# A change to a kernel

A Trainium2 kernel in Tile. Each change is traced through the code before it is run; then its result is given, and at the end why.

## The inputs

From the reference program:

~~~python
D_MODEL = 1024
BATCH = 1
SEQ = 512
DEPTH = 1
HEAD_DIM = 64
A_HEADS = 6
A_BRANCHES = ((128, 1), (512, 4), (2048, 16))
B_HEADS = 4
B_KEY_DIM = 32
B_VAL_DIM = 64
B_GATE_RANK = 16
B_GATE_TAU = 16.0
B_CHUNK = 16
C_HEADS = 6
C_BLOCK = 256
C_TOPK = 3
C_QCHUNK = 16
REL_BUCKETS = 32
REL_MAX_DIST = 2048
D_FF = 4 * D_MODEL
EPS = 1e-6
NEG_INF = -1e30
A_WIDTH = A_HEADS * HEAD_DIM
B_QK = B_HEADS * B_KEY_DIM
B_WIDTH = B_HEADS * B_VAL_DIM
C_WIDTH = C_HEADS * HEAD_DIM
MIX_WIDTH = A_WIDTH + B_WIDTH + C_WIDTH
IN_SIZES = (A_WIDTH, A_WIDTH, A_WIDTH, B_QK, B_QK, B_WIDTH, B_WIDTH, B_GATE_RANK, C_WIDTH, C_WIDTH, C_WIDTH)
IN_WIDTH = sum(IN_SIZES)
kernel_name = "hybrid_dilated_gla_moba_block"
_drawn_inputs = setup_inputs
def setup_inputs(seed: int = 0) -> dict:
    key = jax.random.key(seed)
    ks = jax.random.split(key, 14)
    f32 = jnp.float32
    nrm = lambda k, shape, s: (jax.random.normal(k, shape, f32) * s)
    return {
        "x": nrm(ks[0], (BATCH, SEQ, D_MODEL), 1.0),
        "norm1_w": 1.0 + nrm(ks[1], (DEPTH, D_MODEL), 0.02),
        "w_in": nrm(ks[2], (DEPTH, D_MODEL, IN_WIDTH), D_MODEL ** -0.5),
        "gla_w_a2": nrm(ks[3], (DEPTH, B_GATE_RANK, B_QK), B_GATE_RANK ** -0.5),
        "gla_b_a": nrm(ks[4], (DEPTH, B_QK), 0.1),
        "gla_norm_w": 1.0 + nrm(ks[5], (DEPTH, B_WIDTH), 0.02),
        "w_out": nrm(ks[6], (DEPTH, MIX_WIDTH, D_MODEL), MIX_WIDTH ** -0.5),
        "norm2_w": 1.0 + nrm(ks[7], (DEPTH, D_MODEL), 0.02),
        "w_ff1": nrm(ks[8], (DEPTH, D_MODEL, D_FF), D_MODEL ** -0.5),
        "w_ff2": nrm(ks[9], (DEPTH, D_FF, D_MODEL), D_FF ** -0.5),
        "rel_bias": nrm(ks[10], (REL_BUCKETS, A_HEADS + C_HEADS), 0.2),
        "final_norm_w": 1.0 + nrm(ks[11], (D_MODEL,), 0.02),
    }
def setup_inputs(seed=0):
    import zlib
    import numpy as np
    out = dict(_drawn_inputs(seed))
    spreads = {}
    factors = {'norm1_w': 3.58,
     'gla_b_a': 4.015,
     'gla_norm_w': 8.0,
     'norm2_w': 10.307,
     'final_norm_w': 8.026,
     'rel_bias': 3.944}
    for name, (base, spread) in spreads.items():
        noise = np.random.default_rng([zlib.crc32(name.encode()), seed]).standard_normal(out[name].shape)
        drawn = base * np.exp(spread * noise) if base else spread * noise
        out[name] = __import__('jax').numpy.asarray(drawn.astype(out[name].dtype))
    for name, factor in factors.items():
        out[name] = (out[name] * factor).astype(out[name].dtype)
    return out
~~~

## The kernel

This version passes the check below. Parts that the changes do not touch are left out, as marked.

~~~python
# ... lines 1 to 4 stand in the diff
import concourse.tile as tile
from concourse import mybir
from concourse._compat import with_exitstack
F32 = mybir.dt.float32
F32R = mybir.dt.float32r
I32 = mybir.dt.int32
AF = mybir.ActivationFunctionType
OP = mybir.AluOpType
AX = mybir.AxisListType
S = 512
D = 1024
KT = D // 128
NT = S // 128
# ... lines 18 to 20 left out
LEVELS = (64, 32, 16, 8, 4, 2, 1)
KBS = ((2,), (1, 3), (0,))
KO = (3, 4, 0, 1, 2, 5, 6, 7)
TAU = 1.0 / 16.0
LC, LT, LW, LN, WARM = 1.0, 0.5, 1.0, 0.0, 9
# ... lines 26 to 32 stand in the diff
    def __init__(self, eng, method, args, kw):
        self.eng, self.method, self.args, self.kw = eng, method, args, kw
        self.out = args[0]
        outs = [args[0]]
        inner = [a for a in list(args[1:]) + [v for k, v in kw.items() if k != "accum_out"] if isinstance(a, bass.AP)]
        if kw.get("accum_out") is not None:
            outs.append(kw["accum_out"])
        if method == "tensor_tensor_reduce":
            outs.append(inner.pop())
        self.outs = [o.tensor.name for o in outs]
        self.ins = [a.tensor.name for a in inner] + (self.outs if "accum_op" in kw else [])
        n = 1
        for c in args[0].shape[1:]:
            n *= c
        self.mode = None
        if eng == "tensor":
            self.mode = inner[-1].shape[0] in (32, 64), args[0].shape[0] in (32, 64)
            wide, long = inner[-1].dtype == F32, max(n, 250) / 2400
            if method != "matmul":
                self.cost = 0.109
            elif wide and inner[-1].shape[0] == 32:
                self.cost = 0.0635 if args[0].shape[0] == 128 else 0.016
            elif wide:
                self.cost = 0.002 + max(n / 600 / (1 + (args[0].shape[0] == 64)), 0.21)
            elif inner[-1].shape[0] == 64:
# ... lines 58 to 60 left out
        elif eng == "scalar":
            few = sum(a.shape[-1] == 1 and n > 4 for a in inner) + ("accum_out" in kw)
            self.cost = 0.09 + n / 1200 + 0.093 * few
        elif eng == "vector":
            many = method in ("tensor_scalar", "tensor_copy") and all(a.space == bass.MemoryType.SB for a in inner)
            rate = 0.52 if many else 6.25 if method == "reciprocal" else 1.04
            if method == "tensor_reduce":
                n = 512
            self.cost = 0.075 + n * rate / 1000
            if method == "tensor_tensor_scan":
                self.cost = 1.13
            elif method == "copy_predicated":
                self.cost = 0.58 if args[0].shape[-1] == 1 else 0.33
            elif any(a.shape[-1] == 1 and n > 4 for a in inner) or method == "scalar_tensor_tensor":
                self.cost += 0.055
        elif eng == "gpsimd":
            self.cost = 0.15 + n * (0.9 if method == "memset" else 2.1) / 1000
        if method == "dma_start":
# ... lines 79 to 84 stand in the diff
    def __getattr__(self, method):
        return lambda *args, **kw: Op(self.name, method, args, kw)
class Any:
    def __init__(self, *ops, late=None):
        self.ops = ops
        self.late = late or {}
# ... lines 91 to 98 stand in the diff
        self.free = {k: [0.0] * n for k, n in resources.items()}
        self.streams = []
# ... lines 101 to 116 stand in the diff
            self.mode = op.mode
        self.clock[op.eng] = end
        if op.method == "dma_start":
            if "accum_op" in op.kw:
                self.clock["dma"] = max(self.clock["dma"], end + 1.0) + op.size / op.rate
                end = self.clock["dma"] + 3.0
            elif op.eng == "gpsimd":
                end += 3.0 + op.size / 80e3
            else:
                self.clock["dge"] = max(self.clock["dge"], t) + 0.47
                self.clock["dma"] = max(self.clock["dma"], self.clock["dge"] + 0.65) + op.size / op.rate
# ... lines 128 to 133 stand in the diff
            return self.start(o, st["at"]) + o.cost + st["item"].late.get(o.eng, 0.0)
        return min(st["item"].ops, key=end) if isinstance(st["item"], Any) else st["item"]
    def run(self):
        while self.streams:
            cand, moved = None, False
            for st in list(self.streams):
# ... lines 140 to 146 stand in the diff
                            self.streams.remove(st)
                            break
                    it = st["item"]
                    if isinstance(it, tuple):
                        kind, key = it
                        if kind == "prio":
                            st["prio"] = key
                        elif kind == "delay":
                            st["at"] += key
                        elif kind == "wait":
                            if key not in self.done:
                                break
                            st["at"] = max(st["at"], self.done[key])
                        else:
                            if not self.free[key]:
                                break
                            t = min(self.free[key])
                            self.free[key].remove(t)
                            st["at"] = max(st["at"], t)
                        st["sent"], st["item"] = st["at"], None
                        continue
# ... lines 168 to 175 stand in the diff
                    continue
                if self.streams:
                    raise RuntimeError("streams wait for ever")
                return
            t, _, _, st, o = cand
            end = 0.0
            for x in o if isinstance(o, list) else [o]:
                end = max(end, self.issue(x, t))
# ... lines 184 to 190 stand in the diff
    sp = ctx.enter_context(tc.tile_pool(name="sp", bufs=1))
    dr = ctx.enter_context(tc.tile_pool(name="dr", bufs=1, space=bass.MemoryType.DRAM))
# ... lines 193 to 203 stand in the diff
        return sp.tile(list(shape), F32, name=name, tag="small_" + "_".join(map(str, shape)), bufs=16 if shape[1] <= 2 else 3)
    def bank(tag, name):
        return ps.tile([128, 512], F32, name=name, tag=tag, bufs=BANKS[tag])
    def f32(ap):
        return ap.bitcast(F32)
    def copy(out, src):
        return Any(ACT.activation(out, src, AF.Copy), DVE.tensor_copy(out, src), late=dict(vector=late["copy"]))
    def tt(out, a, b, op, dve=None):
        return Any(DVE.tensor_tensor(out, a, b, op=op), POOL.tensor_tensor(out, a, b, op=op),
                   late=dict(vector=late["tt"] if dve is None else dve))
# ... lines 214 to 220 left out
    rstd = consts.tile([128, NT], F32)
    nrstd = consts.tile([128, NT], F32)
# ... lines 223 to 228 left out
    oneh = [slot("oneh", F32R, (128, 320)) for _ in range(2)]
    alT = slot("alT", F32R, (128, 512))
    xT = [slot("xT") for _ in range(KT)]
# ... lines 232 to 234 left out
    xh = [slot("xh", F32R) for _ in range(KT)]
    xl = [slot("xl", F32R) for _ in range(KT)]
# ... lines 237 to 241 left out
    def piece(key, src, n=1024):
        pieces.append((key, src, n))
    def fetch():
        for key, src, n in pieces:
# ... lines 246 to 261 left out
            raw = raws[key] = big("wraw")
            yield SP.dma_start(raw[:, :n], src)
            fire(("raw", key))
    def parts(key, src, n=1024):
# ... lines 266 to 290 left out
    def cut():
        for key, src, n in pieces:
# ... lines 293 to 301 left out
            yield ("wait", ("raw", key))
# ... lines 303 to 504 left out
        for _ in range(2):
# ... lines 506 to 541 left out
        yield DVE.tensor_tensor(t, y, y, op=OP.mult)
        yield DVE.scalar_tensor_tensor(t, t, -0.5, m, op0=OP.mult, op1=OP.mult)
        yield DVE.scalar_tensor_tensor(y, t, 1.5, y, op0=OP.add, op1=OP.mult)
    def rsqrt(y, m, t):
        yield ACT.activation(y, m, AF.Ln)
        yield ACT.activation(y, y, AF.Exp, scale=-0.5)
# ... lines 548 to 560 left out
        yield POOL.dma_start(gw, bass.AP(tensor=gw_d.tensor, offset=gw_d.offset, ap=[[0, 128], [1, 256]]))
# ... lines 562 to 589 left out
        yield PE.matmul(rps, ones, diag, start=True, stop=True)
# ... lines 591 to 610 left out
    st = {}
# ... lines 612 to 651 left out
        yield DVE.tensor_tensor(ml[m], src, f32(mh[m]), op=OP.subtract)
# ... lines 653 to 668 left out
        yield DVE.tensor_tensor(f, s, lo_, op=OP.add)
# ... lines 670 to 677 left out
    def first():
        for k in range(KT):
# ... lines 680 to 682 left out
            for i, (xx, ww) in enumerate(((xh[k], wh), (xl[k], wh), (xh[k], wl))):
                if i:
                    yield ("wait", (("xl", k), ("w", ("0", k)))[i - 1])
                kw = dict(start=(k == 0 and i == 0), stop=(k == KT - 1 and i == 2))
# ... lines 687 to 692 left out
    def gla():
# ... lines 694 to 713 left out
        yield PE.matmul(zps, wa2s, alT, start=True, stop=True)
        ab = slot("ab")
        la = slot("la")
        yield ACT.activation(ab, zps, AF.Abs, bias=bav)
        yield DVE.tensor_scalar(la, zps, bav, 0.0, op0=OP.add, op1=OP.min)
# ... lines 719 to 721 left out
        yield DVE.tensor_tensor(kB, acc_k, R, op=OP.mult)
# ... lines 723 to 726 left out
        yield ACT.activation(ab, ab, AF.Exp, scale=-1.0)
        yield ACT.activation(ab, ab, AF.Ln, bias=1.0)
        yield DVE.tensor_tensor(la, la, ab, op=OP.subtract)
        b = slot("b")
        yield DVE.tensor_tensor_scan(b, smask, la, 0.0, op0=OP.mult, op1=OP.add)
        fire("b")
        attn = [slot(f"attn{h}", shape=(128, NB, 128)) for h in range(4)]
        lev = {}
# ... lines 735 to 738 left out
        for l0 in range(0, len(LEVELS), 2):
            pair = list(enumerate(LEVELS))[l0:l0 + 2]
            for li, _ in pair:
                yield ("wait", ("lev", li))
# ... lines 743 to 746 left out
            ops = []
# ... lines 748 to 765 left out
            for i, (li, L) in enumerate(pair):
# ... lines 767 to 769 left out
                for h, r in enumerate(("s", "s", "pt", "pt")):
                    o4 = attn[h].rearrange("p n (m l) -> p n m l", l=2 * L)[:, :, :, L:]
                    if L >= 32:
                        for j in range(m):
                            rows, own = (slice(r0, r0 + L) for r0 in (2 * L * j, 64 * i + L * j))
                            yield ACT.activation(o4[rows, :, j], lp[h][own, :NB * L].rearrange("p (n l) -> p n l", n=NB), AF.Copy)
                        if li == pair[-1][0]:
# ... lines 777 to 780 left out
                    if li == pair[-1][0]:
# ... lines 782 to 784 left out
        eq, dv, smk = st["gla"]
        oB = [slot(f"oB{i}", shape=(128, 2, 256)) for i in range(2)]
        ops, op_ = [], []
        for i in range(2):
            yield ("take", "pt")
            op_.append(bank("pt", "op"))
        for n in range(NB):
            o = op_[n // 2][:, n % 2 * 256:n % 2 * 256 + 256]
            vb = vB[n // 2][:, n % 2, :]
            if n:
                ops.append(PE.matmul(o, eq[:, n * 128:(n + 1) * 128], smk[n - 1], start=True, stop=False, skip_group_check=True))
            ops.extend(PE.matmul(o[:, h * 64:(h + 1) * 64], attn[h][:, n, :], vb[:, h * 64:(h + 1) * 64],
                                 start=(n == 0 and h == 0), stop=h == 3, skip_group_check=True) for h in range(4))
        yield ops
        for i in range(2):
            yield DVE.tensor_tensor(oB[i].rearrange("p t c -> p (t c)"), op_[i], dv[i].rearrange("p t c -> p (t c)"), op=OP.add)
            give("pt")
# ... lines 802 to 812 left out
            yield DVE.tensor_tensor(oB[i], oB[i], G[i], op=OP.mult)
        for f in range(2):
            r = "pt"
            yield ("take", r)
            yp = bank(r, "yp")
# ... lines 818 to 823 stand in the diff
            m = S // (2 * L)
            e = slot("e")
            kq = slot("kq")
            bv, ev, kv, qv, kqv = (x.rearrange("p (m l) -> p m l", l=2 * L) for x in (b, e, kB, qB, kq))
            ref = bv[:, :, L - 1:L].to_broadcast([128, m, L])
# ... lines 829 to 833 left out
            lev[li] = kq
            fire(("lev", li))
    def carry(b, kB, qB):
# ... lines 837 to 840 left out
        yield ACT.activation(ek, ek, AF.Exp, scale=TAU)
        yield DVE.tensor_tensor(ek, kB, ek, op=OP.mult)
# ... lines 843 to 845 left out
        yield ACT.activation(eq, b, AF.Exp, scale=TAU)
        yield DVE.tensor_tensor(eq, qB, eq, op=OP.mult)
        qk = slot("qk")
        yield DVE.tensor_tensor(qk, qB, kB, op=OP.mult)
        yield ("take", "g")
        ktp = bank("g", "ktp")
# ... lines 852 to 859 left out
        dv = [slot("dv", shape=(128, 2, 256)) for _ in range(2)]
# ... lines 861 to 868 left out
        ups = [bank("g", "up"), bank("o", "up")]
# ... lines 870 to 872 left out
        s01, m01, s2m2 = (slot(x, shape=(128, 2, 256)) for x in ("s01", "m01", "s2m2"))
# ... lines 874 to 879 left out
                give("go"[n - 1])
            yield DVE.tensor_tensor(smk[n], sn[n], bmask, op=OP.mult)
        st["gla"] = (eq, dv, smk)
        fire("carry")
    def attention():
# ... lines 885 to 890 stand in the diff
                yield SP.dma_start(nb[e], bass.AP(tensor=tab.tensor, offset=tab.offset + (2 * p + e) * 640, ap=[[1, 128], [1, 512]]))
            yield ("wait", ("qk", p))
            (qh, ql), (kh, kl) = st[p]
            P = []
            A2 = slot("P2", shape=(128, 2, 256))
# ... lines 896 to 928 stand in the diff
            if p == 5:
                give("w")
                fire("scores")
            for kbs in KBS:
                for e in range(2):
                    spawn(turn(P[e], kbs, (p, e)), 0)
    turns = []
    def turn(P, kbs, key):
        for qb in range(min(kbs), NB):
            yield ("wait", (*key, qb))
        yield ("take", "pt")
        pt = bank("pt", "ptp")
        n = 0
        off = {}
        ops = []
        for kb in kbs:
            off[kb] = n
            for qb in range(kb, NB):
                ops.append(PE.transpose(pt[:, n:n + 128], P[qb][:, kb * 128:(kb + 1) * 128], flip))
                n += 128
        yield ops
        if key[0] == 5:
            turns.append(key)
            if len(turns) == 6:
                fire("turns")
        spawn(turned(pt, n, off, kbs, key), 1)
    def values():
        for ps_ in ((0, 1), (2, 3), (4,), (5,)):
            for p in ps_:
                yield ("wait", ("v", p // 3, NT - 1))
                for kbs in KBS:
                    for e in range(2):
                        yield ("wait", ("th", p, e, kbs))
            pos = []
            for r in "og"[:len(ps_)]:
                yield ("take", r)
                pos.append(bank(r, "po"))
            ops = []
            for p, po in zip(ps_, pos):
                for kbs in KBS:
                    th = [st.pop(("th", p, e, kbs))[0] for e in range(2)]
                    n = 0
                    for kb in kbs:
                        w_ = slice(n, n + 512 - 128 * kb)
                        n = w_.stop
                        for e in range(2):
                            rows = slice(64 * e, 64 * e + 64)
                            v = vS[p // 3, kb][:, p % 3 * 128 + 64 * e:p % 3 * 128 + 64 * e + 64]
# ... lines 977 to 982 stand in the diff
        mn, z, rz = (small(x, (128, 1)) for x in ("mn", "z", "rz"))
        yield DVE.tensor_tensor_reduce(P, s, nb, 1.0, 3e38, OP.add, OP.min, mn)
        if last:
            give(last)
        yield ACT.activation(P, P, AF.Exp, bias=mn, scale=-1.0, accum_out=z)
        yield DVE.reciprocal(rz, z)
        yield Any(DVE.tensor_scalar(P, P, rz, None, op0=OP.mult), ACT.activation(P, P, AF.Copy, scale=rz),
                  late=dict(vector=LN))
        fire(key)
    def turned(pt, n, off, kbs, key):
        th = slot("th")
        yield Any(ACT.activation(th[:, :n], pt[:, :n], AF.Copy), DVE.tensor_copy(th[:, :n], pt[:, :n]),
                  late=dict(vector=late["copy"]))
        give("pt")
        st["th", *key, kbs] = (th, off)
        fire(("th", *key, kbs))
    def dense(acc, w, ah, al, first, last, ks=range(8), cols=slice(0, 512), k0=0):
        wh, wl = w
        ks = list(ks)
        for i, k in enumerate(ks):
            w_ = slice((k0 + i) * 128, (k0 + i + 1) * 128)
            yield [PE.matmul(acc, ww[:, w_], xx[:, cols], start=(first and i + j == 0),
                             stop=(last and i == len(ks) - 1 and j == 2))
                   for j, (ww, xx) in enumerate(((wh, ah[k]), (wh, al[k]), (wl, ah[k])))]
    def v_out(n, q, acc):
        b_, targets = next((p[1], p[3]) for p in PRODUCTS if p[0] == n)
# ... lines 1009 to 1020 left out
        elif n == 5:
            give("og"[q])
# ... lines 1023 to 1036 left out
        gates.extend(tuple(slot(x, shape=(128, 2, 256)) for x in ("sg", "rg")) for _ in range(2))
# ... lines 1038 to 1040 left out
        for n, b_, first_, _ in PRODUCTS:
# ... lines 1042 to 1085 left out
        st[p] = [(q2[:, 0], q2[:, 1])]
# ... lines 1087 to 1091 left out
        yield DVE.tensor_tensor(tk, acc, R, op=OP.mult)
# ... lines 1093 to 1113 left out
        yield ACT.activation(y, sg, AF.Ln, bias=1.0)
        yield ACT.activation(y, y, AF.Exp, scale=-1.0)
        yield DVE.scalar_tensor_tensor(d, sg, 1.0, y, op0=OP.add, op1=OP.mult)
        yield DVE.scalar_tensor_tensor(d, d, -2.0, y, op0=OP.add, op1=OP.mult)
        yield DVE.tensor_tensor(rg, d, rg, op=OP.mult)
# ... lines 1119 to 1123 left out
    def new(name, dt=F32):
# ... lines 1125 to 1144 left out
    def inv_rms(t, last=False):
# ... lines 1146 to 1154 left out
        yield DVE.scalar_tensor_tensor(tmp, y, y, m, op0=OP.mult, op1=OP.mult)
# ... lines 1156 to 1169 left out
        yield DVE.tensor_tensor(x3[t, half], x3[t, half], acc, op=OP.subtract if n in (2, 4) else OP.add)
# ... lines 1171 to 1176 left out
    def y_out(t, half, y):
# ... lines 1178 to 1185 left out
        pt = bank(r, "yps")
# ... lines 1187 to 1203 left out
    def split(hi, lo, src):
        yield ACT.activation(hi, src, AF.Copy)
        yield DVE.tensor_tensor(lo, src, f32(hi), op=OP.subtract)
    def subtract(a, b, c):
        yield DVE.tensor_tensor(a, b, c, op=OP.subtract)
    def y_parts():
        spare = []
        def parts_of(n, src):
            if n == 6 or n == 4:
                yield ("take", "big")
                pair = [big("yp", F32R, (128, 4, 256))]
# ... lines 1215 to 1217 left out
                pair = [[t[:, 0:2], t[:, 2:4]] for t in pair]
            else:
                pair = [[new("yp", F32R) for _ in range(2)] for _ in range(2)]
# ... lines 1221 to 1247 left out
    def out_proj():
        bk = {}
        def part(n, q, ms):
            b_ = {1: "Y", 3: "Z", 5: "Z"}.get(n, "X")
# ... lines 1252 to 1310 left out
    def h_out(c, n, q, bk):
        u = (1, c)
        b_ = {0: "X", 1: "Y", 3: "Z", 5: "Z"}.get(n, "X")
# ... lines 1314 to 1329 left out
        else:
            m = {1: 0, 2: 5, 4: 3}[n]
            yield ("wait", ("part", c, m, q))
# ... lines 1333 to 1339 left out
        yield Any(ACT.activation(h, h, AF.Square), DVE.tensor_tensor(h, h, h, op=OP.mult), late=dict(vector=1.0))
# ... lines 1341 to 1394 left out
    def add(c, i, q, acc):
        n, b_, _, targets = PRODUCTS[i]
# ... lines 1397 to 1439 left out
        yield ACT.activation(xw, xw, AF.Copy, scale=y)
# ... lines 1441 to 1447 left out
        yield SP.dma_start(fw, bass.AP(tensor=fw_d.tensor, offset=fw_d.offset, ap=[[0, 128], [1, 1024]]))
        yield ACT.activation(fw, fw, AF.Copy, scale=-0.5)
        fire("fw")
    def ffn():
        def unit(u):
# ... lines 1453 to 1457 left out
            for o, (n, b_, first_, _) in enumerate(PRODUCTS):
                for q in range(2):
# ... lines 1460 to 1462 left out
                    else:
                        yield ("wait", ("read", u, b_, q))
# ... lines 1465 to 1467 left out
                    for ip in range(2):
# ... lines 1469 to 1472 left out
                        for i in range(2):
                            begin, end = first_ and ip == 0 and i == 0, ip == 1 and i == 1
                            ops = []
                            if layer == 1:
                                for f in range(2):
                                    ws = slice(i * 512 + (2 * q + f) * 128, i * 512 + (2 * q + f) * 128 + 128)
                                    for j, (ww, yy) in enumerate(((wh, ah), (wh, al), (wl, ah))):
                                        ops.append(PE.matmul(acc[:, f * 256:f * 256 + 256], ww[:, ws], yy[:, i],
                                                             start=begin and f + j == 0, stop=end and j == 2, skip_group_check=True))
                            else:
                                ws = slice(i * 512, i * 512 + 512)
                                ts = slice(q * 128, q * 128 + 128)
                                for j, (aa, ww) in enumerate(((ah, wh), (al, wh), (ah, wl))):
                                    ops.append(PE.matmul(acc, aa[:, i, ts], ww[:, ws], start=begin and j == 0, stop=end and j == 2,
                                                         skip_group_check=True))
                            if not halves:
                                yield ops
                        if q:
                            give_w()
                            if layer == 2:
                                give("part")
                    if halves:
                        yield ("take", "mm")
                        nb = bank("mm", "f2X")
                        spawn(last_add(q, acc, slice(0, 256), None), -1)
                        for cols in (slice(0, 256), slice(256, 512)):
                            if cols.start:
                                yield ("wait", "begun")
                            to = acc if cols.start else nb
                            for ip in range(2):
                                ah, al = A[c, n, ip]
                                wh, wl = loaded[u, n, ip]
                                yield [PE.matmul(to[:, cols], aa[:, i, ts], ww[:, i * 512 + cols.start:i * 512 + cols.stop],
                                                 start=(not cols.start and ip + i + j == 0), stop=(ip + i == 2 and j == 2),
                                                 skip_group_check=True)
                                       for i in range(2) for j, (aa, ww) in enumerate(((ah, wh), (al, wh), (ah, wl)))]
                            spawn(last_add(q, to, cols, cols.start > 0), -1)
                    elif layer == 1:
                        spawn(h_out(c, n, q, bk), 0)
                    else:
                        spawn(add(c, o, q, acc), -1 if u == units[-1] and n == 6 else 0)
        for u in units:
            if u == units[-1]:
                for _ in range(6):
                    give("part")
# ... lines 1518 to 1527 stand in the diff
    for k in range(KT):
# ... lines 1529 to 1539 stand in the diff
    def start():
# ... lines 1541 to 1547 stand in the diff
        for z in (rb, stat[:, :256], *oneh, alT):
            yield POOL.memset(z if z.dtype == F32 else f32(z), 0.0)
        yield DVE.tensor_scalar(nw2, nw[:, 1], -0.5, None, op0=OP.mult)
        yield DVE.tensor_scalar(nnw, nw[:, 0], -1.0, None, op0=OP.mult)
        yield ("take", "mm")
        warm = bank("mm", "warm")
        for _ in range(WARM):
# ... lines 1555 to 1563 left out
        spawn(scaled_x(k), 2)
    spawn(x_sums(), 0.9)
    spawn(fetch_x3(), 3)
    spawn(main(), 9)
    spawn(gla(), 1)
# ... lines 1569 to 1574 stand in the diff
    large = np.minimum(16 + (logv * np.float32(16)).astype(np.int32), 31)
    return np.where(n < 16, n, large)
def _constants():
    d = 511 - np.arange(640)
    oh = np.zeros((96, 640), np.float32)
    oh[_bucket(d), np.arange(640)] = -1.0
    cnt = ((d >= 0) & (d <= 128)).astype(np.int32) + ((d >= 0) & (d % 4 == 0)) + ((d >= 0) & (d % 16 == 0))
    oh[32] = np.where(cnt > 0, -np.log(np.maximum(cnt, 1)), BIG)
    oh[33] = np.where(d >= 0, 0.0, BIG)
    hi = (oh[32].view(np.int32) & -4096).view(np.float32)
    oh[34], oh[32], oh[64:] = oh[32] - hi, hi, oh[:32]
    ind = np.zeros((2, 12), np.float32)
    ind[0, :6] = 1.0
    ind[1, 6:] = 1.0
    cst = np.zeros((128, 1028), np.float32)
    cst[:, :128] = np.eye(128)
    cst[:, 128:256] = np.eye(128)[::-1]
    p = np.arange(128)
    cst[:, 256:512] = p[:, None] // 32 == np.arange(256)[None, :] // 64
    cst[:, 512:1024] = np.arange(512)[None, :] % 128 != 0
    cst[p, 1024 + p // 32] = 1.0
    lm = np.zeros((128, len(LEVELS), 64), np.int32)
    for li, L in enumerate(LEVELS):
        i = np.array([x for x in range(128) if x // L % 2 == 1])
        j = np.arange(128)
        lm[:, li, :] = (j[:, None] // L % 2 == 0) & (j[:, None] // (2 * L) == i[None, :] // (2 * L))
    return oh, ind, cst, lm
def kernel(x, norm1_w, w_in, gla_w_a2, gla_b_a, gla_norm_w, w_out, norm2_w, w_ff1, w_ff2, rel_bias, final_norm_w):
    import concourse.bacc as _bacc
    from concourse.bass_utils import run_bass_kernel_spmd as _run
    a = [np.asarray(t) for t in (x, norm1_w, w_in, gla_w_a2, gla_b_a, gla_norm_w, w_out, norm2_w, w_ff1, w_ff2,
# ... lines 1606 to 1609 left out
    aq, ak, av, bq, bk, bv, br, ba, cq, ck, cv = np.split(
        wi, [384, 768, 1152, 1280, 1408, 1664, 1920, 1936, 2320, 2704], axis=1)
    def kt(w):
        return w.reshape(w.shape[0] // 128, 128, w.shape[1])
    w0 = kt(np.concatenate([bv, ba, bq, bk], axis=1))
    wv = np.stack([kt(np.concatenate([v, br[:, i * 128:(i + 1) * 128]], axis=1)).reshape(4, 2, 128, 512)
                   .transpose(0, 2, 1, 3).reshape(4, 128, 1024) for i, v in enumerate((av, cv))])
    def cols(w):
        m = w.shape[1] // 128
        return w.reshape(-1, 128, m, 128).transpose(2, 1, 0, 3)
    q_ = np.concatenate([cols(aq), cols(cq)])
    k_ = np.concatenate([cols(ak), cols(ck)])
    wqk = np.stack([q_, k_], axis=1).reshape(12, 128, 1024)
    wo = w_out[0].reshape(8, 128, 1024)[list(KO)].reshape(2, 2, 2, 128, 2, 512).transpose(0, 4, 1, 3, 2, 5).reshape(2, 2, 2, 128, 1024)
    w1 = w_ff1[0].reshape(2, 2, 2, 128, NC, 2, 512).transpose(4, 0, 5, 1, 3, 2, 6).reshape(NC, 2, 2, 2, 128, 1024)
    w2 = w_ff2[0].reshape(NC, 2, 2, 2, 128, 2, 512).transpose(0, 1, 5, 2, 4, 3, 6).reshape(NC, 2, 2, 2, 128, 1024)
    nw = np.stack([n.reshape(8, 128).T for n in (norm1_w, norm2_w)], axis=1)
# ... lines 1627 to 1640 stand in the diff
~~~

## The check

Each version is built for the chip and then run in the instruction-level simulator with its race detector on. The run must end, and the outputs must be finite and agree with the reference within bounds. A version can fail by a data race, a semaphore race, a deadlock, NaN or inf, wrong values, a read of memory that it has not written, or a refusal by the build. The simulator fills memory that was never written with NaN and refuses most reads of bytes that still belong to an earlier tile. Tile gives a tile its slot at its first write; tiles of one tag take their slots in the order in which the code first writes them, while other ready work may be reordered; a deadlock over slots is found when the kernel is built.

## Change 1, to the kernel above

~~~diff
--- before.py
+++ after.py
@@ -1,4 +1,5 @@
 import math
+import random
 from contextlib import ExitStack
 import numpy as np
 import concourse.bass as bass
@@ -26,7 +27,12 @@
 SWITCH = 0.2
 BIGS, SLOTS, WPAIRS = 25, 52, 5
 NC = 4
+SEED, BIAS, RESERVE = 85, 0.3, 5
+PAIRS, VPOS = 3, 4
 O_ORDER = (0, 1, 3, 5, 2, 4, 6)
+SCORES = {0: ((3, 2, 0, 1),), 1: ((3, 2, 0, 1),), 2: ((3, 2, 0, 1),), 3: ((3,), (2, 0, 1)), 4: ((3,), (2, 0, 1)), 5: ((3,), (2, 0), (1,))}
+SHARED = {(p, 0): 2 for p in range(6)}
+HOMES = {0: {3: ('s', 's'), 2: ('o', 'g'), 1: ('pt', 'pt')}, 1: {3: ('s', 's'), 2: ('o', 'g'), 1: ('pt', 'pt')}, 2: {3: ('s', 's'), 2: ('o', 'g'), 1: ('pt', 'pt')}, 3: {3: ('s', 's'), 2: ('s', 's'), 1: ('o', 'g')}, 4: {3: ('s', 's'), 2: ('s', 's'), 1: ('o', 'g')}, 5: {3: ('s', 's'), 2: ('s', 's'), 1: ('s', 's')}}
 PRODUCTS = ((0, "X", True, ((0, 0),)), (1, "Y", True, ((0, 0),)), (3, "Z", True, ((1, 1),)), (5, "Z", False, ((0, 1),)),
             (2, "X", False, ((0, 1),)), (4, "X", False, ((1, 1),)), (6, "X", False, ((1, 0),)))
 class Op:
@@ -79,6 +85,8 @@
             self.cost = 0.9 if "accum_op" in kw else 0.06
             self.rate = 170e3 if "accum_op" in kw else 320e3
             self.size = 4 * n * args[0].shape[0]
+class Counted(Exception):
+    pass
 class Engine:
     def __init__(self, name):
         self.name = name
@@ -91,8 +99,12 @@
 PE, ACT, DVE, POOL, SP = (Engine(n) for n in ("tensor", "scalar", "vector", "gpsimd", "sync"))
 class Plan:
     LAT = 0.12
-    def __init__(self, nc, resources):
+    def __init__(self, nc, resources, uses=None):
         self.nc = nc
+        self.uses, self.count, self.key, self.left = uses, {}, {}, {}
+        self.slots, self.current, self.top = [0.0] * SLOTS, None, dict(key=(), slots=0, kids=0)
+        self.rng = random.Random(SEED)
+        self.reserve, self.owed = RESERVE, 24
         self.clock = dict(tensor=0.0, scalar=0.0, vector=0.0, gpsimd=0.0, sync=0.0, dge=0.0, dma=0.0)
         self.ready = {}
         self.done = {}
@@ -101,16 +113,40 @@
         self.now = 0.0
         self.mode = None
     def spawn(self, gen, prio=0):
-        self.streams.append(dict(gen=gen, prio=prio, item=None, at=self.now, sent=None, n=len(self.streams)))
+        by = self.current or self.top
+        by["kids"] += 1
+        self.streams.append(dict(gen=gen, prio=prio, item=None, at=self.now, sent=None, n=len(self.streams), slots=0, kids=0,
+                                 key=(*by["key"], by["kids"]), bias=self.rng.uniform(0, BIAS) if self.now < 180.0 else 0.0))
+    def own(self, name):
+        by = self.current or self.top
+        by["slots"] += 1
+        self.key[name] = by["key"], by["slots"], name.split("_")[0]
     def fire(self, key, t=None):
         self.done[key] = self.now if t is None else t
     def give(self, res):
         self.free[res].append(self.now)
     def start(self, op, at):
-        return max([self.clock[op.eng], at] + [self.ready.get(n, 0.0) for n in op.ins])
+        t = max([self.clock[op.eng], at] + [self.ready.get(n, 0.0) for n in op.ins])
+        if self.uses is not None:
+            new = len({n for n in op.outs + op.ins if n in self.key and n not in self.left})
+            if new:
+                if op.outs[0].startswith(("nb", "P0", "P1", "P2", "th")):
+                    new += self.reserve
+                elif op.outs[0].startswith(("h_", "Ah", "Al", "s_")):
+                    new += max(0, self.owed)
+                t = max(t, sorted(self.slots)[new - 1]) if new <= len(self.slots) else math.inf
+        return t
     def issue(self, op, at):
-        getattr(getattr(self.nc, op.eng), op.method)(*op.args, **op.kw)
+        if self.nc is not None:
+            getattr(getattr(self.nc, op.eng), op.method)(*op.args, **op.kw)
         t = self.start(op, at)
+        held = {n for n in op.outs + op.ins if n in self.key}
+        for n in held:
+            self.count[self.key[n]] = self.count.get(self.key[n], 0) + 1
+            if self.uses is not None and n not in self.left:
+                self.slots.remove(min(self.slots))
+                self.owed -= n.startswith(("yp", "ys"))
+                self.left[n] = self.uses.get(self.key[n]) or max(v for k, v in self.uses.items() if k[2] == self.key[n][2])
         end = t + op.cost
         if op.mode:
             end += SWITCH * (self.mode not in (None, op.mode))
@@ -128,6 +164,10 @@
                 end = self.clock["dma"] + 2.0
         for n in op.outs:
             self.ready[n] = max(self.ready.get(n, 0.0), end + self.LAT)
+        for n in held if self.uses is not None else ():
+            self.left[n] -= 1
+            if self.left[n] == 0:
+                self.slots.append(end + self.LAT)
         return end
     def best(self, st):
         def end(o):
@@ -140,7 +180,7 @@
                 while True:
                     if st["item"] is None:
                         try:
-                            moved = True
+                            moved, self.current = True, st
                             self.now = st["sent"] if st["sent"] is not None else st["at"]
                             st["item"] = st["gen"].send(st["sent"])
                         except StopIteration:
@@ -168,8 +208,8 @@
                     o = self.best(st)
                     first = o[0] if isinstance(o, list) else o
                     t = max(self.start(x, st["at"]) for x in (o if isinstance(o, list) else [o]))
-                    if cand is None or (t, st["prio"], st["n"]) < cand[:3]:
-                        cand = (t, st["prio"], st["n"], st, o)
+                    if t < math.inf and (cand is None or (t, st["prio"] + st["bias"], st["n"]) < cand[:3]):
+                        cand = (t, st["prio"] + st["bias"], st["n"], st, o)
                     break
             if cand is None:
                 if moved:
@@ -184,7 +224,7 @@
             st["item"], st["sent"] = None, end
 @with_exitstack
 def hybrid_block_kernel(ctx: ExitStack, tc: tile.TileContext, xT_d, x_d, w0_d, wv_d, wqk_d, wo_d, w1_d, w2_d,
-                        nw_d, ba_d, wa2_d, gw_d, fw_d, rb_d, oh_d, cst_d, lm_d, out_d):
+                        nw_d, ba_d, wa2_d, gw_d, fw_d, rb_d, oh_d, cst_d, lm_d, out_d, uses=None, emit=True):
     nc = tc.nc
     consts = ctx.enter_context(tc.tile_pool(name="consts", bufs=1))
     wp = ctx.enter_context(tc.tile_pool(name="wp", bufs=BIGS))
@@ -193,11 +233,13 @@
     ps = ctx.enter_context(tc.tile_pool(name="ps", bufs=2, space=bass.MemoryType.PSUM))
     ctx.enter_context(tc.manual_schedule())
     BANKS = dict(mm=2, s=2, pt=2, o=1, g=1)
-    plan = Plan(nc, dict(BANKS, raw=3, rawv=5, rawo=8, w=WPAIRS, big=BIGS, raw2=3, part=5, lev=4, xp=2))
+    plan = Plan(nc if emit else None, dict(BANKS, raw=3, rawv=5, rawo=8, w=WPAIRS, big=BIGS, raw2=3, part=5, lev=4, xp=2, pair=PAIRS), uses)
     spawn, fire, give = plan.spawn, plan.fire, plan.give
     late = dict(copy=LC, tt=LT)
     def slot(name, dt=F32, shape=(128, 512)):
-        return sp.tile(list(shape), dt, name=name, tag="slot", bufs=SLOTS)
+        t = sp.tile(list(shape), dt, name=name, tag="slot", bufs=SLOTS)
+        plan.own(t.tensor.name)
+        return t
     def big(name, dt=F32, shape=(128, 1024)):
         return wp.tile(list(shape), dt, name=name, tag="big", bufs=BIGS)
     def small(name, shape):
@@ -818,6 +860,9 @@
             yield [PE.transpose(yp[:, t * 128:(t + 1) * 128], oB[t // 2][:, t % 2, f * 128:(f + 1) * 128], ident)
                    for t in range(NT)]
             spawn(mix_out(3 + f, yp, r), 1)
+        yield ("wait", ("v", 0, NT - 1))
+        yield ("wait", ("v", 1, NT - 1))
+        plan.reserve = 0
     def levels(b, kB, qB, lev):
         for li, L in enumerate(LEVELS):
             yield ("take", "lev")
@@ -885,6 +930,7 @@
         yield ("wait", "tab")
         yield ("wait", "attn")
         for p in range(6):
+            yield ("take", "pair")
             nb = []
             for e in range(2):
                 nb.append(slot("nb"))
@@ -896,33 +942,32 @@
             for e in range(2):
                 A0, A1 = slot("P0"), slot("P1")
                 P.append([A1[:, 384:512], A2[:, e], A1[:, 0:384], A0[:, 0:512]])
-            for qbs in ((3, ), (2, 0, 1)) if p in (1, 2, 3, 4) else ((3,), (2, 0), (1,)):
-                apart = len(qbs) > 1 and 1 in qbs
-                sps, sps1 = [], []
-                for e in range(2):
-                    yield ("take", "s")
-                    sps.append(bank("s", "sps"))
-                    if apart:
-                        yield ("take", "og"[e])
-                        sps1.append(bank("og"[e], "sps"))
-                ops, at, n0 = [], {}, 0
+            for qbs in SCORES[p]:
+                sps, last = {}, {}
+                for qb in qbs:
+                    last[SHARED.get((p, qb), qb)] = qb
+                for b_ in last:
+                    for e, r in enumerate(HOMES[p][b_]):
+                        yield ("take", r)
+                        sps[b_, e] = bank(r, "sps")
+                ops, at = [], {}
                 for qb in qbs:
                     n = 128 * (qb + 1)
                     qs = slice(qb * 128, (qb + 1) * 128)
+                    b_ = SHARED.get((p, qb), qb)
+                    n0 = 0 if qb == b_ else 128 * (b_ + 1)
                     for e in range(2):
-                        at[qb, e] = sps1[e][:, :n] if apart and qb == 1 else sps[e][:, n0:n0 + n]
+                        at[qb, e] = sps[b_, e][:, n0:n0 + n]
                     for j, (qq, kk) in enumerate(((qh, kh), (ql, kh), (qh, kl))):
                         for e in range(2):
                             rows = slice(64 * e, 64 * e + 64)
                             ops.append(PE.matmul(at[qb, e], qq[rows, qs], kk[rows, :n], start=(j == 0), stop=(j == 2),
                                                  skip_group_check=True))
-                    if not (apart and qb == 1):
-                        n0 += n
                 yield ops
-                last = [x for x in qbs if not (apart and x == 1)][-1]
                 for qb in qbs:
+                    b_ = SHARED.get((p, qb), qb)
                     for e in range(2):
-                        free = "og"[e] if apart and qb == 1 else "s" if qb == last else None
+                        free = HOMES[p][b_][e] if qb == last[b_] else None
                         spawn(softmax(P[e][qb], at[qb, e], nb[e][:, 384 - 128 * qb:512], (p, e, qb), free), 1)
             give("big")
             give("big")
@@ -977,6 +1022,8 @@
                             ops.append(PE.matmul(po[rows, 128 * kb:], v, th[e][:, w_], start=(kb == 2), stop=(kb == 0),
                                                  skip_group_check=True))
             yield ops
+            for p in ps_:
+                give("pair")
             for p, po, r in zip(ps_, pos, "og"):
                 spawn(mix_out(p if p < 3 else p + 2, po, r), 1)
     def softmax(P, s, nb, key, last):
@@ -1518,10 +1565,10 @@
             yield from unit(u)
     def main():
         yield from first()
-        for p in range(2):
+        for p in range(VPOS):
             yield from qk_proj(p)
         yield from v_proj()
-        for p in range(2, 6):
+        for p in range(VPOS, 6):
             yield from qk_proj(p)
         yield from out_proj()
         yield from ffn()
@@ -1529,11 +1576,11 @@
         piece(("0", k), w0_d[k], 528)
         if k < KT - 1:
             piece(("x", k + 1), xT_d[k + 1])
-    for p in range(2):
+    for p in range(VPOS):
         for i in range(2):
             piece(("qk", p, i), wqk_d[2 * p + i])
     piece("v", None)
-    for p in range(2, 6):
+    for p in range(VPOS, 6):
         for i in range(2):
             piece(("qk", p, i), wqk_d[2 * p + i])
     piece("o", None)
@@ -1541,7 +1588,8 @@
         yield ACT.dma_start(nw, nw_d)
         yield SP.dma_start(xT[0], xT_d[0])
         fire(("x", 0))
-        nc.scalar.preload_act_table_set("natural_log_exp_and_others")
+        if emit:
+            nc.scalar.preload_act_table_set("natural_log_exp_and_others")
         plan.clock["scalar"] += 1.3
         yield DVE.memset(ones, 1.0)
         yield DVE.memset(eps, EPS)
@@ -1569,6 +1617,8 @@
     spawn(attention(), 0)
     spawn(values(), 0)
     plan.run()
+    if not emit:
+        raise Counted(plan)
 def _bucket(n):
     n = np.maximum(n, 0)
     logv = np.log(np.maximum(n, 1).astype(np.float32) / 16).astype(np.float32) / np.float32(math.log(2048 / 16))
@@ -1627,14 +1677,19 @@
     ins = dict(xT=x[0].T.reshape(8, 128, 512), x=x[0], w0=w0, wv=wv, wqk=wqk, wo=wo, w1=w1, w2=w2, nw=nw,
                ba=gla_b_a.reshape(128, 1), wa2=np.concatenate([gla_w_a2[0]] * 3), gw=gla_norm_w.reshape(1, 256), fw=final_norm_w.reshape(1, 1024),
                rb=np.concatenate([rel_bias, ind, ind[:1], np.zeros((29, 12), np.float32), rel_bias]), oh=oh, cst=cst, lm=lm)
-    nc = _bacc.Bacc("TRN2", target_bir_lowering=False, num_devices=1)
-    arrays, args = {}, []
-    for name, arr in ins.items():
-        arr = np.ascontiguousarray(arr)
-        arrays[f"in_{name}"] = arr
-        args.append(nc.dram_tensor(f"in_{name}", arr.shape, mybir.dt.from_np(arr.dtype), kind="ExternalInput").ap())
-    args.append(nc.dram_tensor("out_0", (512, 1024), F32, kind="ExternalOutput").ap())
-    with tile.TileContext(nc) as tc:
-        hybrid_block_kernel(tc, *args)
+    arrays, uses = {}, None
+    for emit in (False, True):
+        nc = _bacc.Bacc("TRN2", target_bir_lowering=False, num_devices=1)
+        args = []
+        for name, arr in ins.items():
+            arr = np.ascontiguousarray(arr)
+            arrays[f"in_{name}"] = arr
+            args.append(nc.dram_tensor(f"in_{name}", arr.shape, mybir.dt.from_np(arr.dtype), kind="ExternalInput").ap())
+        args.append(nc.dram_tensor("out_0", (512, 1024), F32, kind="ExternalOutput").ap())
+        try:
+            with tile.TileContext(nc) as tc:
+                hybrid_block_kernel(tc, *args, uses=uses, emit=emit)
+        except Counted as e:
+            uses = e.args[0].count
     r = _run(nc, [arrays], core_ids=[0])
     return np.ascontiguousarray(r.results[0]["out_0"]).reshape(1, 512, 1024)
~~~

### Trace

1. The diff, hunk by hunk.
- Imports `random`, and adds `SEED, BIAS, RESERVE`, `PAIRS, VPOS = 3, 4`, and the tables `SCORES`, `SHARED`, `HOMES`, which name PSUM tags s, o, g, pt.
- `Counted`: an exception that carries the plan.
- `Plan.__init__`, `spawn`, `own`: a stream key, a slot key per tile name, a random bias on priority.
- `start`, `issue`: a model of the 52 slots of tag "slot"; nothing is emitted when `nc` is None.
- `run`: sets `current`, skips candidates at infinity, adds the bias to the priority.
- Kernel signature: `uses`, `emit`; resource `pair=3`; `slot` registers its tile.
- `gla`: two waits at its end, then `plan.reserve = 0`.
- `attention`: takes "pair"; scores use banks from `HOMES`, offsets from `SHARED`.
- `values`: gives "pair". `main` and the pieces: v moves after four qk projections.
- `start()`: the table preload only when emitting. `Counted` is raised at the end. `kernel` builds twice.

2. Two builds. With `emit=False`, `Plan` gets `nc=None`, and `issue` guards its one emitting line with `if self.nc is not None`. The printed direct call, `nc.scalar.preload_act_table_set`, is guarded by `if emit`. DRAM tensors are declared on a fresh `_bacc.Bacc` for each pass, so names do not clash. `raise Counted(plan)` leaves the `with` block as an exception and `except Counted as e` picks up `e.args[0].count`. The second pass has `emit=True`, raises nothing, and `nc`, `arrays` afterwards are those of the real build. Direct calls in left-out lines cannot be checked.

3. Are keys equal in both passes? A stream key is `(*by["key"], by["kids"])`, counted per parent, and a tile key is that plus a counter per stream. On the printed lines neither depends on global order. The name part drops what follows the first underscore. If a shared list is filled by different streams in the two passes, `self.uses.get(...) or max(...)` supplies a count. Too low a count adds a slot to the model early, too high a count never; neither touches the emitted dependencies. Closed as to data.

4. Slot model. `self.slots` starts with 52 zeros, equal to `SLOTS`. At an op's first use of a name, `self.slots.remove(min(self.slots))` takes one; at its last counted use the end time returns. `new` counts outputs and inputs not in `left`, so a first write by an op with one new output needs one slot. P and th tiles need 5 more while `reserve` is 5; h, Ah, Al, s need `owed`, up to 24, more. Can a list with more new tiles than slots underflow? The printed lists are PE ops whose outputs are PSUM banks; those names are not in `key`. Their SBUF inputs were written before, so `new` is 0. Closed.

5. Can all candidates be infinite? Then `cand is None`, and without movement "streams wait for ever". P tiles need 6 free slots until gla ends. Three pairs hold at most 2 nb plus 3 P tiles each, 15, plus th. gla's tail waits on ("v", 0/1, 3), and v comes from main after `qk_proj(3)`. main does not wait on a P tile in the printed lines. While gla runs its tiles leave the model as uses run out. The sum over left-out tiles cannot be formed; the printed lines show no cycle.

6. "pair". attention takes for p=0, 1, 2 and stops at p=3. values gives two after group (0,1), which waits for ("v", 0, 3) and all th of p=0, 1. Those th come from `turn` streams of pairs that have already begun. After that p=3 and p=4 go; group (2,3) gives two more and p=5 goes. The wait in (2,3) needs p=3, which is already admitted. No cycle. Does v need attention(3)? main makes qk 0..3 first, whose bigs are partly returned by `give("big")` of p=0..2; attention(3) is not needed on a printed line.

7. Piece order. The qk pieces for p=0..3, then "v", then 4 and 5, match `main`: both loops use `VPOS`. Sequential fetching and consumption agree. Closed.

8. Score offsets. For p=0, qbs=(3,2,0,1): `last` = {3:3, 2:0, 1:1}. Banks: s,s; o,g; pt,pt. qb=3 uses columns 0:512, qb=2 0:384, qb=0 has `n0 = 128*3 = 384`, so 384:512, and qb=1 0:256. For p=3: first (3,) in s,s; then (2,0,1) with 2 and 0 in s,s and 1 in o,g. For p=5: (3,), (2,0), (1,), all s. Every qb from 0 to 3 occurs once for each p, and each lies inside 512 columns.

9. `start=(j == 0)` for qb=0 in the bank of qb=2. The Trainium skill's PSUM page says a first matmul clears the written bits of the whole bank on its quadrants, not data. In `ops`, qb=2's three j steps come before qb=0's, so qb=2 is finished when its bits go. e=0 and e=1 use separate banks and both write all 128 query partitions. TensorE's matmuls complete in program order by the PSUM page. Closed.

10. Giving a shared bank. `free = HOMES[p][b_][e] if qb == last[b_]` gives the bank in the softmax of qb=0, after its `tensor_tensor_reduce`. The stream for qb=2 reads the same bank. Previously equal priorities left the earlier stream first. Now `st["prio"] + st["bias"]` lets qb=0 go first. Does that permit reuse too early? All softmax streams start at the same time, so the next DVE candidate is often qb=2 at the DVE clock. A new taker's PE write must be issued before that read. For p=3 and 4 the next user of s is attention itself, priority 0 plus bias, and it needs both s banks. If both qb=0 streams precede a qb=2 stream, attention's time could tie with DVE's and win. Then the new bank's first write would precede the old tile's last read in code order, possibly a slot cycle, which would be found at build.

11. Size of that window. The PE must be free no later than the DVE clock; main's products keep it loaded in lists of several matmuls, and other priority streams compete. `random.Random(SEED)` makes the order fixed. Whether the tie occurs depends on clocks over left-out lines. The suspicion stays open, as a possible D and not a certain one. Data cannot be corrupted silently: Tile's slot release waits for all accessors.

12. Two pt banks. attention for p=0..2 now takes pt twice after s,s,o,g; gla takes pt twice for `op_`. Each could hold one and wait for the other for ever. This requires pts to become free one at a time while both wait. gla gives its level banks in the order s, s, pt, pt, and its later code takes pt again. If attention has s,s,o,g by the first pt give, a split is conceivable; when "attn" fires and what carry holds lie in left-out lines. carry itself takes only g and o, and printed lines show no s or pt there. The case would stop already in the counting pass with `RuntimeError`. Open, possible.

13. o and g against values and v. values takes "o" then "g", attention takes s,s,o,g: one order for o and g in both, and values needs nothing after them. Its `yield ops` waits for inputs already fired. Closed.

14. New operands. No op has a new dtype, engine or memory; score reads remain one PSUM input for DVE plus an SBUF nb. P's views are unchanged, and each is written by its softmax before its transpose, through `("wait", (*key, qb))`. PSUM still totals 2+2+2+1+1 = 8 banks. No SBUF pool grows.

15. Weighing. No wrong offset, unwritten read or illegal operand was found. The riskiest new access is the write into a bank whose qb=2 reader may be behind qb=0 under the bias; Tile orders the memory, so only a deadlock remains possible (steps 10 and 12). The schedule is fixed by one seed, and neither cycle follows from the printed lines. The forecast is a pass, with deadlock as the main alternative.

Verdict before the run: it passes the check (chance of passing: 69 in 100).

### Result

The version passed the check. It also gave the right result on a Trainium2 chip.

## Why change 1 passed

A near version deadlocked:

~~~text
DeadlockException: Deadlock detected!
Tile y_1324 (needed by I-1412, InstActivation from kernel.py::115) is waiting for a slot of tag 'slot' of pool 'sp' (bufs=52); all of that tag's slots are held by P0_1171, P0_1173, P1_1172, P1_1174, P2_1170, R_98, Rn8_99, attn0_636, attn1_637, attn2_638, attn3_639, cst_80, dv_1131, dv_1132, eq_875, kend_1120, misc_82, nb_1205, nb_1232, nb_1378, nb_1380, rg_687, rg_689, sg_686, sg_688, th_1329, th_1334, vB0_117, vB1_118, v_1012, v_1082, v_1318, v_720, v_823, v_956, v_986, xh_101, xh_102, xh_103, xh_104, xh_105, xh_106, xh_107, xh_108, xl_109, xl_110, xl_111, xl_112, xl_113, xl_114, xl_115, xl_1 [cut]
[cut]
~~~

From that version to this one (the hunks that bear on the fault; 7 others are left out):

~~~diff
--- before.py
+++ after.py
@@ -27,8 +28,10 @@
 BIGS, SLOTS, WPAIRS = 25, 52, 5
 NC = 4
+SEED, BIAS, RESERVE = 85, 0.3, 5
+PAIRS, VPOS = 3, 4
 O_ORDER = (0, 1, 3, 5, 2, 4, 6)
-SCORES = {0: ((3, 2, 0, 1),), 1: ((3, 2, 0, 1),), 2: ((3,), (2, 0, 1)), 3: ((3,), (2, 0, 1)), 4: ((3,), (2, 0, 1)), 5: ((3,), (2, 0), (1,))}
+SCORES = {0: ((3, 2, 0, 1),), 1: ((3, 2, 0, 1),), 2: ((3, 2, 0, 1),), 3: ((3,), (2, 0, 1)), 4: ((3,), (2, 0, 1)), 5: ((3,), (2, 0), (1,))}
 SHARED = {(p, 0): 2 for p in range(6)}
-HOMES = {0: {3: ('s', 's'), 2: ('o', 'g'), 1: ('pt', 'pt')}, 1: {3: ('s', 's'), 2: ('o', 'g'), 1: ('pt', 'pt')}, 2: {3: ('s', 's'), 2: ('s', 's'), 1: ('o', 'g')}, 3: {3: ('s', 's'), 2: ('s', 's'), 1: ('o', 'g')}, 4: {3: ('s', 's'), 2: ('s', 's'), 1: ('o', 'g')}, 5: {3: ('s', 's'), 2: ('s', 's'), 1: ('s', 's')}}
+HOMES = {0: {3: ('s', 's'), 2: ('o', 'g'), 1: ('pt', 'pt')}, 1: {3: ('s', 's'), 2: ('o', 'g'), 1: ('pt', 'pt')}, 2: {3: ('s', 's'), 2: ('o', 'g'), 1: ('pt', 'pt')}, 3: {3: ('s', 's'), 2: ('s', 's'), 1: ('o', 'g')}, 4: {3: ('s', 's'), 2: ('s', 's'), 1: ('o', 'g')}, 5: {3: ('s', 's'), 2: ('s', 's'), 1: ('s', 's')}}
 PRODUCTS = ((0, "X", True, ((0, 0),)), (1, "Y", True, ((0, 0),)), (3, "Z", True, ((1, 1),)), (5, "Z", False, ((0, 1),)),
             (2, "X", False, ((0, 1),)), (4, "X", False, ((1, 1),)), (6, "X", False, ((1, 0),)))
@@ -95,6 +100,10 @@
 class Plan:
     LAT = 0.12
-    def __init__(self, nc, resources):
+    def __init__(self, nc, resources, uses=None):
         self.nc = nc
+        self.uses, self.count, self.key, self.left = uses, {}, {}, {}
+        self.slots, self.current, self.top = [0.0] * SLOTS, None, dict(key=(), slots=0, kids=0)
+        self.rng = random.Random(SEED)
+        self.reserve, self.owed = RESERVE, 24
         self.clock = dict(tensor=0.0, scalar=0.0, vector=0.0, gpsimd=0.0, sync=0.0, dge=0.0, dma=0.0)
         self.ready = {}
@@ -105,5 +114,12 @@
         self.mode = None
     def spawn(self, gen, prio=0):
-        self.streams.append(dict(gen=gen, prio=prio, item=None, at=self.now, sent=None, n=len(self.streams)))
+        by = self.current or self.top
+        by["kids"] += 1
+        self.streams.append(dict(gen=gen, prio=prio, item=None, at=self.now, sent=None, n=len(self.streams), slots=0, kids=0,
+                                 key=(*by["key"], by["kids"]), bias=self.rng.uniform(0, BIAS) if self.now < 180.0 else 0.0))
+    def own(self, name):
+        by = self.current or self.top
+        by["slots"] += 1
+        self.key[name] = by["key"], by["slots"], name.split("_")[0]
     def fire(self, key, t=None):
         self.done[key] = self.now if t is None else t
@@ -111,8 +127,25 @@
         self.free[res].append(self.now)
     def start(self, op, at):
-        return max([self.clock[op.eng], at] + [self.ready.get(n, 0.0) for n in op.ins])
+        t = max([self.clock[op.eng], at] + [self.ready.get(n, 0.0) for n in op.ins])
+        if self.uses is not None:
+            new = len({n for n in op.outs + op.ins if n in self.key and n not in self.left})
+            if new:
+                if op.outs[0].startswith(("nb", "P0", "P1", "P2", "th")):
+                    new += self.reserve
+                elif op.outs[0].startswith(("h_", "Ah", "Al", "s_")):
+                    new += max(0, self.owed)
+                t = max(t, sorted(self.slots)[new - 1]) if new <= len(self.slots) else math.inf
+        return t
     def issue(self, op, at):
-        getattr(getattr(self.nc, op.eng), op.method)(*op.args, **op.kw)
+        if self.nc is not None:
+            getattr(getattr(self.nc, op.eng), op.method)(*op.args, **op.kw)
         t = self.start(op, at)
+        held = {n for n in op.outs + op.ins if n in self.key}
+        for n in held:
+            self.count[self.key[n]] = self.count.get(self.key[n], 0) + 1
+            if self.uses is not None and n not in self.left:
+                self.slots.remove(min(self.slots))
+                self.owed -= n.startswith(("yp", "ys"))
+                self.left[n] = self.uses.get(self.key[n]) or max(v for k, v in self.uses.items() if k[2] == self.key[n][2])
         end = t + op.cost
         if op.mode:
@@ -132,4 +165,8 @@
         for n in op.outs:
             self.ready[n] = max(self.ready.get(n, 0.0), end + self.LAT)
+        for n in held if self.uses is not None else ():
+            self.left[n] -= 1
+            if self.left[n] == 0:
+                self.slots.append(end + self.LAT)
         return end
     def best(self, st):
@@ -172,6 +209,6 @@
                     first = o[0] if isinstance(o, list) else o
                     t = max(self.start(x, st["at"]) for x in (o if isinstance(o, list) else [o]))
-                    if cand is None or (t, st["prio"], st["n"]) < cand[:3]:
-                        cand = (t, st["prio"], st["n"], st, o)
+                    if t < math.inf and (cand is None or (t, st["prio"] + st["bias"], st["n"]) < cand[:3]):
+                        cand = (t, st["prio"] + st["bias"], st["n"], st, o)
                     break
             if cand is None:
@@ -197,9 +234,11 @@
     ctx.enter_context(tc.manual_schedule())
     BANKS = dict(mm=2, s=2, pt=2, o=1, g=1)
-    plan = Plan(nc, dict(BANKS, raw=3, rawv=5, rawo=8, w=WPAIRS, big=BIGS, raw2=3, part=5, lev=4, xp=2))
+    plan = Plan(nc if emit else None, dict(BANKS, raw=3, rawv=5, rawo=8, w=WPAIRS, big=BIGS, raw2=3, part=5, lev=4, xp=2, pair=PAIRS), uses)
     spawn, fire, give = plan.spawn, plan.fire, plan.give
     late = dict(copy=LC, tt=LT)
     def slot(name, dt=F32, shape=(128, 512)):
-        return sp.tile(list(shape), dt, name=name, tag="slot", bufs=SLOTS)
+        t = sp.tile(list(shape), dt, name=name, tag="slot", bufs=SLOTS)
+        plan.own(t.tensor.name)
+        return t
     def big(name, dt=F32, shape=(128, 1024)):
         return wp.tile(list(shape), dt, name=name, tag="big", bufs=BIGS)
@@ -822,4 +861,7 @@
                    for t in range(NT)]
             spawn(mix_out(3 + f, yp, r), 1)
+        yield ("wait", ("v", 0, NT - 1))
+        yield ("wait", ("v", 1, NT - 1))
+        plan.reserve = 0
     def levels(b, kB, qB, lev):
         for li, L in enumerate(LEVELS):
@@ -889,4 +931,5 @@
         yield ("wait", "attn")
         for p in range(6):
+            yield ("take", "pair")
             nb = []
             for e in range(2):
@@ -980,4 +1023,6 @@
                                                  skip_group_check=True))
             yield ops
+            for p in ps_:
+                give("pair")
             for p, po, r in zip(ps_, pos, "og"):
                 spawn(mix_out(p if p < 3 else p + 2, po, r), 1)
@@ -1572,4 +1618,6 @@
     spawn(values(), 0)
     plan.run()
+    if not emit:
+        raise Counted(plan)
 def _bucket(n):
     n = np.maximum(n, 0)
@@ -1630,13 +1678,18 @@
                ba=gla_b_a.reshape(128, 1), wa2=np.concatenate([gla_w_a2[0]] * 3), gw=gla_norm_w.reshape(1, 256), fw=final_norm_w.reshape(1, 1024),
                rb=np.concatenate([rel_bias, ind, ind[:1], np.zeros((29, 12), np.float32), rel_bias]), oh=oh, cst=cst, lm=lm)
-    nc = _bacc.Bacc("TRN2", target_bir_lowering=False, num_devices=1)
-    arrays, args = {}, []
-    for name, arr in ins.items():
-        arr = np.ascontiguousarray(arr)
-        arrays[f"in_{name}"] = arr
-        args.append(nc.dram_tensor(f"in_{name}", arr.shape, mybir.dt.from_np(arr.dtype), kind="ExternalInput").ap())
-    args.append(nc.dram_tensor("out_0", (512, 1024), F32, kind="ExternalOutput").ap())
-    with tile.TileContext(nc) as tc:
-        hybrid_block_kernel(tc, *args)
+    arrays, uses = {}, None
+    for emit in (False, True):
+        nc = _bacc.Bacc("TRN2", target_bir_lowering=False, num_devices=1)
+        args = []
+        for name, arr in ins.items():
+            arr = np.ascontiguousarray(arr)
+            arrays[f"in_{name}"] = arr
+            args.append(nc.dram_tensor(f"in_{name}", arr.shape, mybir.dt.from_np(arr.dtype), kind="ExternalInput").ap())
+        args.append(nc.dram_tensor("out_0", (512, 1024), F32, kind="ExternalOutput").ap())
+        try:
+            with tile.TileContext(nc) as tc:
+                hybrid_block_kernel(tc, *args, uses=uses, emit=emit)
+        except Counted as e:
+            uses = e.args[0].count
     r = _run(nc, [arrays], core_ids=[0])
     return np.ascontiguousarray(r.results[0]["out_0"]).reshape(1, 512, 1024)
~~~

The place most easily broken is the tag "slot": the build gives a tile its slot at its first write in code order, and 52 slots serve tiles from many streams. That rule comes from the check's own text.

The near version has the same 52 slots, but its `start` looks only at the engine's clock, the stream's time `at` and `ready`, so the planner may emit first writes without counting live tiles. Its message shows this: `y_1324`, wanted by I-1412, an InstActivation, finds every slot held. Among the holders are five P tiles, four `nb`, seven printed `v`, `attn0` to `attn3`, and the `sg`/`rg` tiles. The list is cut and does not name the access that would release one.

This version counts. `self.slots.remove(min(self.slots))` takes a slot at a first use, and `self.slots.append(end + self.LAT)` returns it only once the counted uses of that tile have been issued. `t = max(t, sorted(self.slots)[new - 1]) if new <= len(self.slots) else math.inf`, with `if t < math.inf`, keeps an op out of the emitted order until enough slots are back. The use counts come from the dry pass with `emit=False`. `reserve` keeps five slots from `nb`, P and `th` until `gla` ends, and `("take", "pair")` likely helps by bounding the pairs in flight.

No run separates these guards: removing one alone is not run.

The trace in hindsight. The forecast was right. Steps 4 and 5 come nearest the deciding guard, but step 15 names a PSUM bank as the riskiest place instead of the slot tag.

Step 5 is false: "2 nb plus 3 P tiles each, 15". Each pair makes one `P2`, two `P0` and two `P1`: five P tiles and two `nb`, 7 a pair, 21 for three. The message lists exactly five P tiles.

Step 3 is false: "neither touches the emitted dependencies". `start` decides emission order from these counts, so a count too low could free a slot early and bring back the slot cycle.

The pass settles the doubts of steps 10 and 12 for this seed and schedule only. Step 12 leans on left-out lines. Its sentence "The case would stop already in the counting pass" is false: with `uses` None, `start` counts no slots in that pass, so the two passes can order the takes differently and the case could arise in the emitting pass alone.

To carry over. When a planner fixes the code order of tiles sharing a tag, check that it withholds a first write until enough earlier tiles' last accesses are already emitted to leave it a slot, and that the use counts behind that test match the real accesses.
